# A change to a kernel

A Trainium2 kernel in Tile. Each change is traced through the code before it is run; then its result is given, and at the end why.

## The inputs

From the reference program:

~~~python
D_MODEL = 1024
BATCH = 1
SEQ = 256
DEPTH = 1
N_META = 16
NORM_EPS = 1e-6
HG_HEADS = 8
HG_DK = D_MODEL // HG_HEADS
HG_DV = D_MODEL // HG_HEADS
HG_WIDTH = HG_HEADS * HG_DK
HG_CHUNK = 16
MLA_HEADS = 8
QK_NOPE = 128
QK_ROPE = 64
V_HEAD = 128
Q_LORA = 256
KV_LORA = 256
ROPE_THETA = 10000.0
ATTN_BLOCK = 128
FFN_HIDDEN = ((8 * D_MODEL + 3 * 256 - 1) // (3 * 256)) * 256
IN_SIZES = (HG_WIDTH, HG_WIDTH, HG_WIDTH, HG_WIDTH,
            Q_LORA, KV_LORA, QK_ROPE,
            D_MODEL, D_MODEL)
IN_COLS = sum(IN_SIZES)
DEPTH_2 = 2
D_MIX = D_MODEL
D_CONV = D_MIX // 2
CONV_WIDTH = 31
N_HEADS = 8
HEAD_DIM = 64
D_ATTN = N_HEADS * HEAD_DIM
N_IDX_HEADS = 8
IDX_DIM = 64
TOPK_MAX = 256
Q_BLOCK = 64
POS_BLOCK = 128
LN_EPS = 1e-5
IDX_SCALE = IDX_DIM ** -0.5
IDX_W_SCALE = N_IDX_HEADS ** -0.5
DEEPNORM_ALPHA = (2.0 * DEPTH_2) ** 0.25
DEEPNORM_BETA = (8.0 * DEPTH_2) ** -0.25
D_IN = sum(IN_SIZES_2)
_drawn_inputs = setup_inputs
def setup_inputs(seed=0):
    out = dict(first_inputs(seed))
    for name, value in second_inputs(seed + 1).items():
        if name != "x":
            out[name + "_2"] = value
    return out
def setup_inputs(seed=0):
    import zlib
    import numpy as np
    out = dict(_drawn_inputs(seed))
    spreads = {}
    factors = {'b_gate': 6.228,
     'lb_logits': 2.87,
     'q_a_norm_g': 4.014,
     'kv_a_norm_g': 3.595,
     'ffn_post_g': 2.691,
     'conv_b_2': 8.0,
     'conv_ln_g_2': 8.0,
     'conv_ln_b_2': 8.0,
     'post_ln_g_2': 3.706,
     'post_ln_b_2': 4.009}
    for name, (base, spread) in spreads.items():
        noise = np.random.default_rng([zlib.crc32(name.encode()), seed]).standard_normal(out[name].shape)
        drawn = base * np.exp(spread * noise) if base else spread * noise
        out[name] = __import__('jax').numpy.asarray(drawn.astype(out[name].dtype))
    for name, factor in factors.items():
        out[name] = (out[name] * factor).astype(out[name].dtype)
    return out
~~~

## The kernel

This version passes the check below. Parts that the changes do not touch are left out, as marked.

~~~python
import math
from contextlib import ExitStack
import numpy as np
import concourse.bass as bass
import concourse.tile as tile
from concourse import mybir
from concourse._compat import with_exitstack
F32 = mybir.dt.float32
F32R = mybir.dt.float32r
BF16 = mybir.dt.bfloat16
I32 = mybir.dt.int32
AF = mybir.ActivationFunctionType
ALU = mybir.AluOpType
AX = mybir.AxisListType
PSUM = bass.MemoryType.PSUM
P = 128
D = 1024
KD = D // P
NM = 16
S = 256
L = NM + S
NH = 8
FH = 2816
KF = FH // P
DIN2 = 4168
CW = 31
PADW = CW - 1
UW = PADW + L + 2
NDVE = 1
ORDER = [4, 6, 0, 2]
TOPK = min(256, L // 4)
EPS = 1e-6
LN_EPS = 1e-5
ALPHA = 4.0 ** 0.25
NEG = -1e30
MARK = -3.4e38
BIGV = 3.0e38
W1 = NM + P
XC = ((NM, P), (NM + P, P))
C_ID = 0
C_B1 = C_ID + 128
C_B2 = C_B1 + W1
C_COS = C_B2 + L
C_SIN = C_COS + L
C_HM = C_SIN + L
C_BM = C_HM + 8
C_DL = C_BM + 16
C_END = C_DL + 32
LEVELS = (0, 1, 2, 4, 8, 16)
PR = {}
_r = 0
for _n, _c in (("mix_pre", 8), ("lb", 16), ("b_gate", 16), ("hg_norm", 1), ("qa", 2), ("kva", 2), ("ffn_pre", 8),
               ("conv_b", 8), ("ln_g", 8), ("ln_b", 8), ("post_g", 16), ("post_b", 16)):
    PR[_n] = _r
    _r += _c
NPR = _r
PARAMS = (("mix_pre", "mix_pre_g"), ("lb", "lb_logits"), ("b_gate", "b_gate"), ("hg_norm", "hg_norm_g"),
          ("qa", "q_a_norm_g"), ("kva", "kv_a_norm_g"), ("ffn_pre", "ffn_pre_g"), ("conv_b", "conv_b_2"),
          ("ln_g", "conv_ln_g_2"), ("ln_b", "conv_ln_b_2"), ("post_g", "post_ln_g_2"), ("post_b", "post_ln_b_2"))
C_CW = NPR
C_WV = C_CW + 2 * 4 * CW
C_PRM = C_WV + 2 * P
def weight_plan():
    def by_cols(name, layer, starts, width=P):
        return [(name, layer, ((c, c + width),), 0, KD) for c in starts]
    def by_rows(name, layer, kt):
        return [(name, layer, ((hf * 512, hf * 512 + 512),), k, 2) for hf in range(2) for k in range(0, kt, 2)]
    p = by_cols("w_in", 0, list(range(0, 4608, P)) + list(range(4672, 6720, P))) + by_cols("w_in", 0, [4608], 64)
    p += [("w_kv_b", 0, ((512 * i, 512 * i + 512),), 0, 2) for i in range(4)]
# ... lines 70 to 74 left out
    for l in range(2):
        p += by_cols("w_in_2", l, range(0, 4096, P)) + by_cols("w_in_2", l, [4096], 72) + by_rows("w_out_2", l, KD)
    return p
def chunk_size(ch):
    return P * ch[4] * sum(b - a for a, b in ch[2])
def pack_weights(inputs):
    parts = []
    for name, layer, cols, k0, kn in weight_plan():
        w = inputs[name][layer][k0 * P:(k0 + kn) * P]
        w = np.concatenate([w[:, a:b] for a, b in cols], axis=1) if len(cols) > 1 else w[:, cols[0][0]:cols[0][1]]
        parts.append(w.reshape(kn, P, -1).transpose(1, 0, 2).reshape(-1))
    return np.concatenate(parts)
def pack_params(inputs):
    cols = [inputs[src].reshape(-1, P).T for _, src in PARAMS]
    cv = inputs["conv_w_2"]
    cols.append(cv.reshape(2, 4 * CW, P).transpose(2, 0, 1).reshape(P, -1))
    pad = np.concatenate([cv, np.zeros((2, 1, 512), cv.dtype)], axis=1)
    cols.append(pad.reshape(2, 8, 4, 4, 4, 32).transpose(2, 5, 0, 3, 4, 1).reshape(P, -1))
    return np.ascontiguousarray(np.concatenate(cols, axis=1))
def const_tables():
    c = np.zeros((P, C_END), np.float32)
    c[:, C_ID:C_ID + P] = np.eye(P, dtype=np.float32)
    q = np.arange(P)[:, None]
    c[:, C_B1:C_B1 + W1] = np.where(np.arange(W1)[None] <= q + NM, 0.0, NEG)
    c[:, C_B2:C_B2 + L] = np.where(np.arange(L)[None] <= q + W1, 0.0, NEG)
    inv = np.float32(1.0) / (np.float32(10000.0) ** (np.arange(0, 64, 2, dtype=np.float32) / np.float32(64)))
    ang = np.arange(L, dtype=np.float32)[None, :] * inv[:, None].astype(np.float32)
# ... lines 102 to 110 left out
    for i, h in enumerate(LEVELS):
        if h == 0:
            m[:, i] = s == t
        else:
            m[:, i] = (s // (2 * h) == t // (2 * h)) & (s % (2 * h) < h) & (t % (2 * h) >= h)
    return c, m
@with_exitstack
def tile_two_blocks(ctx, tc, a, out, dbg=None):
    nc = tc.nc
    V, A, G, T = nc.vector, nc.scalar, nc.gpsimd, nc.tensor
    cp = ctx.enter_context(tc.tile_pool(name="cp", bufs=1))
    sp = ctx.enter_context(tc.tile_pool(name="sp", bufs=1))
    wp = ctx.enter_context(tc.tile_pool(name="wp", bufs=3))
    tp = ctx.enter_context(tc.tile_pool(name="tp", bufs=2))
    sm = ctx.enter_context(tc.tile_pool(name="sm", bufs=2))
    dp = ctx.enter_context(tc.tile_pool(name="dp", bufs=2, space=bass.MemoryType.DRAM))
    pa = ctx.enter_context(tc.tile_pool(name="pa", bufs=4, space=PSUM))
    pm = ctx.enter_context(tc.tile_pool(name="pm", bufs=4, space=PSUM))
    def big(tag, shape, dt=F32, name=None):
        return sp.tile(shape, dt, tag=tag, name=name or tag)
    def tmp(shape, tag, dt=F32, bufs=None, name=None):
        return tp.tile(shape, dt, tag=tag, name=name or tag, bufs=bufs)
    def psa(name="acc"):
        return pa.tile([P, 512], F32, tag="acc", name=name)
    def psm(name="mis"):
        return pm.tile([P, 512], F32, tag="mis", name=name)
    def dump(name, ap):
        if dbg and name in dbg:
            nc.sync.dma_start(dbg[name], ap)
# ... lines 140 to 142 left out
    idt = cp.tile([P, P], F32, name="idt")
# ... lines 144 to 147 left out
    prm = cp.tile([P, C_PRM], F32, name="prm")
    nc.sync.dma_start(prm[:, :NPR], a["prm"][:, :NPR])
    def par(key, i=0, n=1):
        return prm[:, PR[key] + i:PR[key] + i + n]
    ident = idt
    ones = cp.tile([P, 1], F32, name="ones")
    V.memset(ones, 1.0)
    onesln = cp.tile([P, P], F32, name="onesln")
    V.memset(onesln, 1.0 / 512)
    wrm = cp.tile([P, 1], F32, name="wrm")
    A.activation(wrm, ones, AF.Tanh)
    mhalf = cp.tile([P, 8], F32, name="mhalf")
    G.memset(mhalf, -0.5)
    def rsqrt(x, n):
        y = sm.tile([P, 8], F32, tag="rsq", name="rsq", bufs=4)
        G.tensor_tensor(y[:, :n], x, mhalf[:, :n], op=ALU.pow)
        return y
    def spans(N):
        return [(o, min(P, N - o)) for o in range(0, N, P)]
    def col_sums(acc, N):
        ps = psm("cols")
        for c, (o, n) in enumerate(spans(N)):
            T.matmul(ps[:n, c:c + 1], lhsT=acc[:, o:o + n], rhs=ones[:, 0:1], start=True, stop=True)
        return ps
    def affine_cols(ps, N, mul, add):
        x = sm.tile([P, 4], F32, tag="rsx", name="rsx")
        nfull = N // P
        V.tensor_scalar(x[:, :nfull], ps[:, :nfull], mul, add, op0=ALU.mult, op1=ALU.add)
        nt = nfull
        if N % P:
            V.memset(x[:, nfull:nfull + 1], 1.0)
            V.tensor_scalar(x[:N % P, nfull:nfull + 1], ps[:N % P, nfull:nfull + 1], mul, add, op0=ALU.mult, op1=ALU.add)
            nt += 1
        return x[:, :nt], nt
    def bcast(r, N):
        pr = psm("rb")
        for c, (o, n) in enumerate(spans(N)):
            T.matmul(pr[:, o:o + n], lhsT=r[:n, c:c + 1].broadcast_to([n, P]), rhs=ident[:n, :n], start=True, stop=True)
        return pr
    def rstd_b(acc, N, dim, eps):
        x, nt = affine_cols(col_sums(acc, N), N, 1.0 / dim, eps)
        return bcast(rsqrt(x, nt), N)
    def sumsq_init(acc, src, N):
        A.activation(acc[:, :N], src, AF.Square)
    def sumsq_add(acc, src, N):
        sq = tmp([P, L], "sq")
        A.activation(sq[:, :N], src, AF.Square)
        V.tensor_tensor(acc[:, :N], acc[:, :N], sq[:, :N], op=ALU.add)
    def split(H, Lo, src, scale=None):
        if scale is None:
            A.activation(H, src, AF.Copy)
            V.tensor_tensor(Lo, src, H.bitcast(F32), op=ALU.subtract)
        else:
            A.activation(H, src, AF.Copy, scale=scale)
            V.scalar_tensor_tensor(Lo, src, scale, H.bitcast(F32), op0=ALU.mult, op1=ALU.subtract)
    offs, o = {}, 0
    for ch in weight_plan():
        offs[ch[0], ch[1], ch[2][0][0], ch[3]] = (o, ch)
        o += chunk_size(ch)
    def load_w(name, layer, c0, k0=0):
        o, ch = offs[name, layer, c0, k0]
        n, kt = chunk_size(ch) // P, ch[4]
        raw = wp.tile([P, 1024], F32, tag="wr", name="wr")
        H = wp.tile([P, 1024], F32R, tag="wh", name="wh")
        Lo = wp.tile([P, 1024], F32R, tag="wl", name="wl")
        nc.sync.dma_start(raw[:, :n], a["wpk"][o:o + P * n].rearrange("(p n) -> p n", p=P))
        A.activation(H[:, :n], raw[:, :n], AF.Copy)
        V.tensor_tensor(Lo[:, :n], raw[:, :n], H[:, :n].bitcast(F32), op=ALU.subtract)
        return (H[:, :n].rearrange("p (k m) -> p k m", k=kt), Lo[:, :n].rearrange("p (k m) -> p k m", k=kt))
    def mm3(ps, w, x, start, stop):
        (wH, wL), (xH, xL) = w, x
        T.matmul(ps, lhsT=wH, rhs=xH, start=start, stop=False)
        T.matmul(ps, lhsT=wH, rhs=xL, start=False, stop=False)
        T.matmul(ps, lhsT=wL, rhs=xH, start=False, stop=stop)
    def gemm_tile(w, c0, mc, xk, N):
        ps = psa()
        kt = len(xk)
        H, Lo = load_w(*w, c0)
        for k in range(kt):
            mm3(ps[:mc, :N], (H[:, k], Lo[:, k]), xk[k], k == 0, k == kt - 1)
        return ps[:mc, :N]
    def ktiles(H, Lo, kt, c0, c1):
        return [(H[:, k, c0:c1], Lo[:, k, c0:c1]) for k in range(kt)]
    def mean_sq(src, acc, dim):
        jk = big("s8", [P, D], name="jk")
        A.activation(jk[:src.shape[0], :src.shape[-1]], src, AF.Square, scale=dim ** -0.5, accum_out=acc)
    ms = sm.tile([P, 4], F32, name="ms1")
    V.memset(ms, 1.0)
    xn = big("s10", [P, 2, D], name="xn")
    mn = big("s11", [NM, D], name="mn")
    mean_sq(xtok[:, 0], ms[:, 0:1], D)
    jk1 = big("s9", [P, D], name="jk1")
# ... lines 240 to 249 left out
        pt = psm()
# ... lines 251 to 254 left out
    cst = cp.tile([P, C_END - C_COS], F32, name="cst")
# ... lines 256 to 258 left out
    hm = cst[:, C_HM - C_COS:C_HM - C_COS + 8]
    biasm = cst[:16, C_BM - C_COS:C_BM - C_COS + 16]
    delta = cst[:, C_DL - C_COS:C_DL - C_COS + 32]
    cw = prm[:, C_CW:C_WV].rearrange("p (l t) -> p l t", l=2)
    wv = prm[:, C_WV:].rearrange("p (l j x) -> p l j x", l=2, j=4)
    lb = cp.tile([P, 6, 8], F32, name="lb")
# ... lines 265 to 271 left out
    c1, c0, c1h, nc1h = lb[:, 2], lb[:, 3], lb[:, 4], lb[:, 5]
    V.tensor_scalar(c1, lb[:, 1], -0.5, 0.5, op0=ALU.mult, op1=ALU.add)
    V.tensor_tensor(c0, lb[:, 1], c1, op=ALU.add)
    V.tensor_scalar(c1h, c1, 0.5, None, op0=ALU.mult)
    V.tensor_scalar(nc1h, c1, -0.5, None, op0=ALU.mult)
    hbg = cp.tile([P, 16], F32, name="hbg")
    V.tensor_scalar(hbg, par("b_gate", 0, 16), 0.5, None, op0=ALU.mult)
    gnh = cp.tile([P, 1], F32, name="gnh")
# ... lines 280 to 282 left out
    u_x = ktiles(uH, uL, KD, NM, L)
    def tanh_of(ps, N, bias=0.0):
        t = tmp([P, L], "th", bufs=2)
        A.activation(t[:, :N], ps, AF.Tanh, scale=0.5, bias=bias)
        return t[:, :N]
# ... lines 288 to 291 left out
        ps = gemm_tile(win, 1024 + h * P, P, u_all, L)
# ... lines 293 to 296 left out
        ps = gemm_tile(win, h * P, P, u_x, S)
# ... lines 298 to 306 left out
    identb = cp.tile([P, P], BF16, name="identb")
    V.tensor_copy(identb, ident)
    cbias = cp.tile([P, W1 + L], BF16, name="cbias")
    V.tensor_copy(cbias, cb32)
    bias1, bias2 = cbias[:, :W1], cbias[:, W1:]
    m2T = cp.tile([P, KD, NM], F32, name="m2T")
    pt = psm("m2")
# ... lines 314 to 339 left out
    def q_update(g, h, tot, off):
        gs = slice(4 * g, 4 * g + 4)
        nb = S // (2 * h)
        qv = Qd[:, gs].rearrange("p h (b two s) -> p h b two s", two=2, s=h)[:, :, :, 1]
        tv = tot[:, gs, off:off + 2 * nb].rearrange("p h (b two) -> p h b two", two=2)[:, :, :, 0]
        if h == 1:
            qv = qv[:, :, :, 0]
            V.tensor_tensor(qv, qv, tv, op=ALU.mult)
        else:
            V.tensor_tensor(qv, qv, tv.unsqueeze(3).broadcast_to([P, 4, nb, h]), op=ALU.mult)
# ... lines 350 to 384 left out
        ps = psm("a12")
# ... lines 386 to 392 left out
    ps = psm("amet")
# ... lines 394 to 399 left out
    dump("Amet", Amet)
    def to_tokens(srcT, Vt, g):
        for c, (o, n) in enumerate(XC):
            pt = psm("vtr")
            for j in range(4):
                T.transpose(pt[:, j * P:j * P + P], srcT[:, j, o:o + n], ident)
            A.copy(Vt[:, c, 4 * g:4 * g + 4], pt.rearrange("p (h t) -> p h t", h=4))
    def meta_part(vm, src, g):
        V.tensor_copy(vm[:, 4 * g:4 * g + 4], src[:, :, 0:NM])
    def meta_values(vm, name):
        pt = psm("vmt")
        T.transpose(pt[:, :P], vm, ident)
        Vz = big("vmz", [P, NH, P], name=name)
        V.tensor_tensor(Vz, pt[:, :P].unsqueeze(1).broadcast_to([P, NH, P]),
                        hm.unsqueeze(2).broadcast_to([P, NH, P]), op=ALU.mult)
        return Vz
# ... lines 416 to 419 left out
        ps = gemm_tile(win, 2048 + h * P, P, u_all, L)
# ... lines 421 to 426 left out
    for c in range(2):
        mso = sm.tile([P, 8], F32, tag="mso", name="mso")
# ... lines 429 to 447 left out
    dump("on", on)
    def swap_halves(dst, src):
        for b in range(4):
            s = b ^ 1
            nc.scalar.dma_start(dst[32 * b:32 * b + 32], src[32 * s:32 * s + 32])
    lat = big("s15", [P, 8, L], F32R, name="lat")
    def norm_small(c0, g_key, xk, N, i0):
        raw = tmp([P, 2, L], "x2", name="raw")
        acc = tmp([P, L], "nacc")
# ... lines 457 to 469 left out
    ps = gemm_tile(win, 4608, 64, u_all, L)
# ... lines 471 to 500 left out
    G.memset(qzv[:64, :, 1], 0.0)
    qr = big("rp0", [P, 4, L], name="qr")
    qs = big("rp1", [P, 4, L], name="qs")
    for p2 in range(4):
        H, Lo = load_w("w_q_b", 0, p2 * 384)
        for j in range(2):
            ps = psa()
            for k in range(2):
                mm3(ps[:, :S], (H[:, k, j * P:j * P + P], Lo[:, k, j * P:j * P + P]), cqn[k], k == 0, k == 1)
            A.mul(qn[:, 2 * p2 + j], ps[:, :S], mscale)
        ps = psa()
        for k in range(2):
            mm3(ps[:, :S], (H[:, k, S:384], Lo[:, k, S:384]), cqn[k], k == 0, k == 1)
        A.mul(qr[:, p2, :S], ps[:, :S], mscale)
    swap_halves(qs[:, :, :S], qr[:, :, :S])
    def rope(dst_lo, dst_hi, r, s, W, o):
        cb = cosT[:, o:o + W].unsqueeze(1).broadcast_to([P, 4, W])
        sb = sinT[:, o:o + W].unsqueeze(1).broadcast_to([P, 4, W])
        V.tensor_tensor(r, r, cb, op=ALU.mult)
        G.tensor_tensor(s, s, sb, op=ALU.mult)
        if dst_hi is None:
            V.tensor_tensor(dst_lo, r, s, op=ALU.add)
        else:
            V.tensor_tensor(r, r, s, op=ALU.add)
            A.copy(dst_lo, r[:64])
            A.copy(dst_hi, r[64:])
    rope(qzv[:64, :, 0], qzv[64:, :, 1], qr[:, :, :S], qs[:, :, :S], S, NM)
    def softmax(sc, hd, W, ps, bias):
        T.matmul(ps, lhsT=identb, rhs=bias, start=False, stop=True)
        row = sc[:, hd, :W]
        mx = sm.tile([P, 2], F32, tag="mx", name="mx", bufs=4)
        V.tensor_reduce(mx[:, 0:1], ps, axis=AX.X, op=ALU.max, negate=True)
        A.activation(row, ps, AF.Exp, bias=mx[:, 0:1], accum_out=mx[:, 1:2])
        V.reciprocal(mx[:, 1:2], mx[:, 1:2])
        A.activation(row, row, AF.Copy, scale=mx[:, 1:2])
    P1 = big("s6", [P, NH, W1], name="P1")
    P2 = big("s4", [P, NH, L], name="P2")
    for qt, (pt_, W, bias) in enumerate(((P1, W1, bias1), (P2, L, bias2))):
        for hd in range(NH):
            ps = psm("sc")
            T.matmul(ps[:, :W], lhsT=qn[:, hd, qt * P:qt * P + P], rhs=kn[:, hd, :W], start=True, stop=False)
            T.matmul(ps[:, :W], lhsT=qz[:, hd, qt * P:qt * P + P], rhs=kr[:, :W], start=False, stop=False)
            softmax(pt_, hd, W, ps[:, :W], bias)
    def transpose_p(P1, P2, PTm, mo, PT1, PT2):
        pt = psm("ptm")
        for i, src in enumerate((P1, P2)):
            pmt = tmp([P, NH, NM], "sq", name="pmt")
            A.copy(pmt, src[:, :, 0:NM])
            T.transpose(pt[:, i * P:i * P + P], pmt, ident)
        A.copy(PTm[:, mo:mo + S], pt[:, :S])
        for g in range(2):
            for src, o, dst in ((P1, NM, PT1[:, :, 0:P]), (P2, NM, PT1[:, :, P:S]), (P2, W1, PT2)):
                pt = psm("ptr")
                for j in range(4):
                    T.transpose(pt[:, j * P:j * P + P], src[:, 4 * g + j, o:o + P], ident)
                A.copy(dst[:, 4 * g:4 * g + 4], pt.rearrange("p (h t) -> p h t", h=4))
    PT1 = big("s5", [P, NH, S], name="PT1")
    PT2 = big("s9", [P, NH, P], name="PT2")
    PTm = big("amet", [P, S], name="PTm")
    transpose_p(P1, P2, PTm, 0, PT1, PT2)
    mlH = big("s7", [P, NH, S], F32R, name="mlH")
    mlL = big("s12", [P, NH, S], F32R, name="mlL")
    for hd in range(NH):
        ps = psm("pv")
        T.matmul(ps[:, :S], lhsT=Vl[:, 0, hd], rhs=PT1[:, hd], start=True, stop=False)
        T.matmul(ps[:, P:S], lhsT=Vl[:, 1, hd], rhs=PT2[:, hd], start=False, stop=False)
# ... lines 567 to 571 left out
    for h in range(NH):
        ps = gemm_tile(win, 3072 + h * P, P, u_x, S)
        t = tanh_of(ps, S)
        V.scalar_tensor_tensor(sg[:, h], t, 1.0, ps, op0=ALU.add, op1=ALU.mult)
    hgH = big("s8", [P, NH, S], F32R, name="hgH")
    hgL = big("s10", [P, NH, S], F32R, name="hgL")
    for hd in range(NH):
        pt = psm("otr")
        for c in range(2):
            T.transpose(pt[:, c * P:c * P + P], on[:, c, hd], ident)
        V.tensor_tensor(sg[:, hd], sg[:, hd], pt[:, :S], op=ALU.mult)
        split(hgH[:, hd], hgL[:, hd], sg[:, hd], gnh)
    mix = big("s15", [P, KD, S], name="mix")
    gates = {}
    for j in range(KD):
        ps = gemm_tile(win, 4672 + j * P, P, u_x, S)
        A.activation(mix[:, j], ps, AF.Tanh, scale=0.5, bias=hbg[:, j:j + 1])
    tb = big("s11", [P, KD, S], name="tb")
    for j in range(KD):
        ps = gemm_tile(win, 5696 + j * P, P, u_x, S)
        A.activation(tb[:, j], ps, AF.Tanh, scale=0.5, bias=hbg[:, 8 + j:9 + j])
    hg_k = ktiles(hgH, hgL, KD, 0, S)
    ml_k = ktiles(mlH, mlL, KD, 0, S)
    for j in range(KD):
        ps = gemm_tile(("w_hg_o", 0), j * P, P, hg_k, S)
        V.scalar_tensor_tensor(mix[:, j], mix[:, j], 1.0, ps, op0=ALU.add, op1=ALU.mult)
    mxH = big("s0", [P, KD, S], F32R, name="mxH")
    mxL = big("s1", [P, KD, S], F32R, name="mxL")
    for j in range(KD):
        ps = gemm_tile(("w_mla_o", 0), j * P, P, ml_k, S)
        V.scalar_tensor_tensor(tb[:, j], tb[:, j], 1.0, ps, op0=ALU.add, op1=ALU.mult)
        V.tensor_tensor(mix[:, j], mix[:, j], tb[:, j], op=ALU.add)
        split(mxH[:, j], mxL[:, j], mix[:, j], 0.5)
    dump("mix", mix)
    def gemm_tok(w, xk, hf, meta=None, order=None):
        pss = [psa() for _ in range(2)]
        pme = psm("meta") if meta is not None else None
        kt = len(xk)
        order = order or list(range(0, kt, 2))
        for k0 in order:
            H, Lo = load_w(*w, hf * 512, k0)
            for j in range(2):
# ... lines 614 to 620 left out
                if meta is not None:
                    T.matmul(pme[:48], lhsT=meta[:, k], rhs=H[:, j], start=st, stop=False)
                    T.matmul(pme[:48], lhsT=meta[:, k], rhs=Lo[:, j], start=False, stop=en)
        return pss if meta is None else (pss, pme)
    def row_bcast(rows):
        t = big("s13", [P, 2, D], name="gb")
        for i, row in enumerate(rows):
            nc.sync.dma_start(t[:, i], row.broadcast_to([P, D]))
        return t[:, 0], t[:, 1]
    def rms_residual(w, xk, gb, rpre=None):
        yg = big("s10", [P, 2, D], name="yg")
        mq = sm.tile([P, 2, 2], F32, tag="mq", name="mq")
# ... lines 633 to 638 left out
        m = sm.tile([P, 2], F32, tag="mq2", name="mq2")
# ... lines 640 to 643 left out
        else:
            rr = sm.tile([P, 2], F32, tag="rr", name="rr")
# ... lines 646 to 655 left out
    def feature_major(src, k):
        pt = psm("ftr")
        for c in range(2):
            T.transpose(pt[:, c * P:c * P + P], src[:, c, k * P:k * P + P], ident)
        return pt[:, :S]
    gb, gb_ffn = row_bcast((a["mix_post_g"], a["ffn_post_g"]))
    rms_residual(("w_out", 0), ktiles(mxH, mxL, KD, 0, S), gb)
    fiH = big("s0", [P, KD, S], F32R, name="fiH")
    fiL = big("s1", [P, KD, S], F32R, name="fiL")
    for j in range(KD):
        split(fiH[:, j], fiL[:, j], feature_major(xtok, j), par("ffn_pre", j))
    ms = sm.tile([P, 2], F32, name="ms2")
    for c in range(2):
        mean_sq(xtok[:, c], ms[:, c:c + 1], D)
    V.tensor_scalar(ms, ms, EPS, None, op0=ALU.add)
    r2c = cp.tile([P, 2], F32, name="r2c")
# ... lines 672 to 677 left out
    aT = ["s3", "s4", "s5"], ["s6", "s7", "s8"]
    aH = [big(aT[0][i], [P, min(8, KF - 8 * i), S], F32R, name=f"aH{i}") for i in range(3)]
    aL = [big(aT[1][i], [P, min(8, KF - 8 * i), S], F32R, name=f"aL{i}") for i in range(3)]
    wfi = ("w_ffn_in", 0)
    for j in range(KF):
        ps = gemm_tile(wfi, j * P, P, fi_k, S)
        gt = tmp([P, L], "rl", name="gt")[:, :S]
        V.tensor_tensor(gt, ps, r2b, op=ALU.mult)
        t = tanh_of(gt, S)
        V.scalar_tensor_tensor(gt, t, 1.0, gt, op0=ALU.add, op1=ALU.mult)
        ps = gemm_tile(wfi, FH + j * P, P, fi_k, S)
        V.tensor_tensor(gt, gt, ps, op=ALU.mult)
        split(aH[j // 8][:, j % 8], aL[j // 8][:, j % 8], gt, 0.5)
    rms_residual(("w_ffn_out", 0), [(aH[j // 8][:, j % 8], aL[j // 8][:, j % 8]) for j in range(KF)], gb_ffn, r2c)
    dump("h2", xtok)
    hH = big("s0", [P, KD, L], F32R, name="hH0")
    hL = big("s1", [P, KD, L], F32R, name="hL0")
    split(hH[:, :, :NM], hL[:, :, :NM], m2T)
    for j in range(KD):
        split(hH[:, j, NM:], hL[:, j, NM:], feature_major(xtok, j))
    for l in range(2):
        last = l == 1
        q0 = NM if last else 0
        NQ = L - q0
        w = ("w_in_2", l)
        k_all = ktiles(hH, hL, KD, 0, L)
        k_x = ktiles(hH, hL, KD, NM, L)
        k_q = k_x if last else k_all
        c3 = big("s3", [P, NH * P + 1200], name="c3")
        c6 = big("s6", [P, NH * W1 + 1024], name="c6")
        u2 = big("s7", [P, 4, UW], name="u2")
        G.memset(u2[:, :, :PADW], 0.0)
        G.memset(u2[:, :, PADW + L:], 0.0)
        ud = dp.tile([4 - NDVE, P, UW], F32, name="ud")
        tg = big("kmz", [P, 4, L], name="tg")
        for j in range(4):
            ps = gemm_tile(w, 512 + j * P, P, k_all, L)
            A.activation(tg[:, j], ps, AF.Tanh, scale=0.5)
        for j in range(4):
            ps = gemm_tile(w, j * P, P, k_all, L)
            V.scalar_tensor_tensor(u2[:, j, PADW:PADW + L], tg[:, j], 1.0, ps, op0=ALU.add, op1=ALU.mult)
            if j >= NDVE:
                nc.gpsimd.dma_start(ud[j - NDVE], u2[:, j])
        kw = tmp([P, L], "nacc", name="kw")
        ps = gemm_tile(w, 4096, 72, k_all, L)
        A.copy(kw[:72], ps)
        wiq = sm.tile([P, 2, 8], F32, tag="wiq", name="wiq")
        pt = psm("wit")
        for t, (o, n) in enumerate(XC):
            T.transpose(pt[:, t * 72:t * 72 + 72], kw[:72, o:o + n], ident[:72, :72])
        A.mul(wiq, pt[:, :144].rearrange("p (t c) -> p t c", t=2)[:, :, 64:72], 8.0 ** -0.5)
        kis = tmp([P, 2, L], "x2", name="kis")
        A.copy(kis[:64, 0], kw[:64])
        A.copy(kis[64:, 0], kw[:64])
        swap_halves(kis[:, 1], kis[:, 0])
        kir = big("kr", [P, L], name=f"kir{l}")
        V.tensor_tensor(kir, kis[:, 0], cosT, op=ALU.mult)
        V.tensor_tensor(kis[:, 1], kis[:, 1], sinT, op=ALU.mult)
        V.tensor_tensor(kir, kir, kis[:, 1], op=ALU.add)
        def proj4(c0, kt, N, dst, scale=1.0):
            for j in range(4):
                ps = gemm_tile(w, c0 + j * P, P, kt, N)
                A.mul(dst[:, j, :N], ps, scale)
        def zero_pad(z):
            zv = z.rearrange("p (a two) t -> p a two t", two=2)
            G.memset(zv[64:, :, 0], 0.0)
            G.memset(zv[:64, :, 1], 0.0)
            return zv[:64, :, 0], zv[64:, :, 1]
        qiz = big("s5", [P, NH, S], name="qiz")
        zlo, zhi = zero_pad(qiz)
        qr = big("rp0", [P, 4, L], name="qir")
        qs = big("rp1", [P, 4, L], name="qis")
        proj4(3584, k_x, S, qr)
        swap_halves(qs[:, :, :S], qr[:, :, :S])
        rope(zlo, zhi, qr[:, :, :S], qs[:, :, :S], S, NM)
        qz = big("s4", [P, NH, L], name="qz2")
        zlo, zhi = zero_pad(qz[:, :, :NQ])
        qr = big("rp0", [P, 4, L], name="q2r")
        qs = big("rp1", [P, 4, L], name="q2s")
        proj4(1536, k_q, NQ, qr, 0.125)
        swap_halves(qs[:, :, :NQ], qr[:, :, :NQ])
        rope(zlo, zhi, qr[:, :, :NQ], qs[:, :, :NQ], NQ, q0)
        kk = big("s9", [P, 4, L], name="kk")
        qr = big("rp0", [P, 4, L], name="k2r")
        qs = big("rp1", [P, 4, L], name="k2s")
        proj4(2048, k_all, L, qr)
        swap_halves(qs, qr)
        rope(kk, None, qr, qs, L, 0)
        sel = tmp([P, 2, L], "x2", name="sel")
        selb = big("selb", [P, 2, L], BF16, name="selb")
        for t, (W, bias) in enumerate(((W1, bias1), (L, bias2))):
            sc = sel[:, t]
            for hd in range(NH):
                ps = psm("isc")
                T.matmul(ps[:, :W], lhsT=qiz[:, hd, t * P:t * P + P], rhs=kir[:, :W], start=True, stop=True)
                rl = tmp([P, L], "rl")
                A.activation(rl[:, :W], ps[:, :W], AF.Relu, scale=0.125)
                V.scalar_tensor_tensor(sc[:, :W], rl[:, :W], wiq[:, t, hd:hd + 1], bias if hd == 0 else sc[:, :W],
                                       op0=ALU.mult, op1=ALU.add)
            if t == 1:
                dump(f"isc{l}", sc)
            left = TOPK
            while left > 0:
                m8 = sm.tile([P, 8], F32, tag="m8", name="m8")
                V.max(m8, sc[:, :W])
                if left < 8:
                    V.memset(m8[:, left:], BIGV)
                V.match_replace(out=sc[:, :W], in_to_replace=m8, in_values=sc[:, :W], imm_value=MARK)
                left -= 8
            V.tensor_scalar(sc[:, :W], sc[:, :W], 2.0 * NEG, NEG, op0=ALU.is_gt, op1=ALU.mult)
            V.tensor_tensor(selb[:, t, :W], sc[:, :W], bias, op=ALU.add)
        vT = big("hv0", [P, 4, L], name="vT2")
        proj4(2560, k_all, L, vT)
        Vt = big("s13", [P, 2, 4, P], name="Vt2")
        to_tokens(vT, Vt, 0)
        Vm = big("vmz", [P, 4, P], name="Vm2")
        pt = psm("vmt")
        vm4 = tmp([P, P], "sq", name="vm4")
        V.tensor_copy(vm4.rearrange("p (a two s) -> p a two s", a=4, two=2)[:, :, 0], vT[:, :, 0:NM])
        V.tensor_copy(vm4.rearrange("p (a two s) -> p a two s", a=4, two=2)[:, :, 1], vT[:, :, 0:NM])
        T.transpose(pt[:, :P], vm4, ident)
        for a4 in range(4):
            V.tensor_tensor(Vm[:, a4].rearrange("p (two v) -> p two v", two=2), pt[:, :P].rearrange("p (two v) -> p two v", two=2),
                            hm[:, 2 * a4:2 * a4 + 2].unsqueeze(2).broadcast_to([P, 2, 64]), op=ALU.mult)
        def silu2(c0, kt, N, dst):
            for j in range(4):
                ps = gemm_tile(w, c0 + j * P, P, kt, N)
                t = tanh_of(ps, N)
                V.scalar_tensor_tensor(dst[:, j, :N], t, 1.0, ps, op0=ALU.add, op1=ALU.mult)
        gz = big("s11", [P, 2, 4, L], name="gz")
        sza, sz = gz[:, 0], gz[:, 1]
        silu2(3072, k_q, NQ, sza)
        c = big("kmz", [P, 4, L], name="cv")
        u4 = c3[:, NH * P:].rearrange("p (g t) -> p g t", g=4)
        w4 = c6[:, NH * W1:].rearrange("p (g b m) -> p g b m", g=4, b=8)
        UT = NQ + 28
        def conv_pe(j):
            G.tensor_tensor(w4.rearrange("p g b m -> p (g b) m"), wv[:, l, j].unsqueeze(2).broadcast_to([P, 32, 32]),
                            delta.unsqueeze(1).broadcast_to([P, 32, 32]), op=ALU.mult)
            for tau in range(4):
                nc.gpsimd.dma_start(u4[32 * tau:32 * tau + 32, :, :UT],
                                    ud[j - NDVE, :, q0 + tau:q0 + tau + UT].rearrange("(g c) t -> c g t", g=4))
            ps = psa("cvp")
            for b in range(8):
                for g in range(4):
                    T.matmul(ps[32 * g:32 * g + 32, :NQ], lhsT=w4[:, g, b], rhs=u4[:, g, 4 * b:4 * b + NQ],
                             start=b == 0, stop=b == 7)
            A.activation(c[:, j, :NQ], ps[:, :NQ], AF.Identity, bias=par("conv_b", 4 * l + j))
        for j in range(NDVE, 3):
            conv_pe(j)
        PTm = big("amet", [P, L], name="PTm2")
        if not last:
            ps = psm("scm")
            for hd in range(NH):
                T.matmul(ps[:NM, hd * NM:hd * NM + NM], lhsT=qz[:, hd, 0:NM], rhs=kk[:, hd // 2, 0:NM], start=True, stop=True)
            Pm = tmp([NM, NH, NM], "sq", name="pm")
            V.tensor_tensor(Pm, ps[:NM, :P].rearrange("p (h s) -> p h s", h=NH),
                            biasm.unsqueeze(1).broadcast_to([NM, NH, NM]), op=ALU.add)
            mm_ = sm.tile([NM, 2, NH], F32, tag="mm_", name="mm_")
            V.tensor_reduce(mm_[:, 0], Pm, axis=AX.X, op=ALU.max)
            V.tensor_tensor(Pm, Pm, mm_[:, 0].unsqueeze(2).broadcast_to([NM, NH, NM]), op=ALU.subtract)
            A.activation(Pm, Pm, AF.Exp)
            V.tensor_reduce(mm_[:, 1], Pm, axis=AX.X, op=ALU.add)
            V.reciprocal(mm_[:, 1], mm_[:, 1])
            V.tensor_tensor(Pm, Pm, mm_[:, 1].unsqueeze(2).broadcast_to([NM, NH, NM]), op=ALU.mult)
            pt = psm("pmt")
            T.transpose(pt[:, :NM], Pm, ident[:NM, :NM])
            A.copy(PTm[:, :NM], pt[:, :NM])
        P1 = c6[:, :NH * W1].rearrange("p (h k) -> p h k", h=NH)
        P2 = big("s8", [P, NH, L], name="P22")
        for t, (pp, W) in enumerate(((P1, W1), (P2, L))):
            for hd in range(NH):
                ps = psm("sc")
                qo = (NM - q0) + t * P
                T.matmul(ps[:, :W], lhsT=qz[:, hd, qo:qo + P], rhs=kk[:, hd // 2, :W], start=True, stop=False)
                softmax(pp, hd, W, ps[:, :W], selb[:, t, :W])
        PT1 = big("s5", [P, NH, S], name="PT12")
        PT2 = c3[:, :NH * P].rearrange("p (h k) -> p h k", h=NH)
        transpose_p(P1, P2, PTm, NM, PT1, PT2)
        yH = big("s12", [P, KD, L], F32R, name=f"yH{l}")
        yL = big("s15", [P, KD, L], F32R, name=f"yL{l}")
        for a4 in range(4):
            ps = psm("pv")
            T.matmul(ps[:, q0:L], lhsT=Vm[:, a4], rhs=PTm[:, q0:L], start=True, stop=False)
            for j in range(2):
                hd = 2 * a4 + j
                T.matmul(ps[64 * j:64 * j + 64, W1:L], lhsT=Vt[:, 1, a4, 64 * j:64 * j + 64], rhs=PT2[:, hd], start=False, stop=False)
                T.matmul(ps[64 * j:64 * j + 64, NM:L], lhsT=Vt[:, 0, a4, 64 * j:64 * j + 64], rhs=PT1[:, hd], start=False, stop=True)
            V.tensor_tensor(sza[:, a4, :NQ], sza[:, a4, :NQ], ps[:, q0:L], op=ALU.mult)
            split(yH[:, 4 + a4, :NQ], yL[:, 4 + a4, :NQ], sza[:, a4, :NQ], 0.5)
        silu2(1024, k_q, NQ, sz)
        conv_pe(3)
        for j in range(NDVE):
            V.tensor_scalar(c[:, j, :NQ], u2[:, j, q0:q0 + NQ], cw[:, l, j:j + 1], par("conv_b", 4 * l + j), op0=ALU.mult, op1=ALU.add)
            for tap in range(1, CW):
                V.scalar_tensor_tensor(c[:, j, :NQ], u2[:, j, q0 + tap:q0 + tap + NQ], cw[:, l, 4 * tap + j:4 * tap + j + 1],
                                       c[:, j, :NQ], op0=ALU.mult, op1=ALU.add)
        dump(f"cv{l}", c)
        acc = tmp([P, L], "nacc")
        V.tensor_tensor(acc[:, :NQ], c[:, 0, :NQ], c[:, 1, :NQ], op=ALU.add)
        for j in (2, 3):
            V.tensor_tensor(acc[:, :NQ], acc[:, :NQ], c[:, j, :NQ], op=ALU.add)
        pmu = psm("mu")
        T.matmul(pmu[:, :NQ], lhsT=onesln, rhs=acc[:, :NQ], start=True, stop=True)
        acc = tmp([P, L], "nacc")
        for j in range(4):
            V.tensor_tensor(c[:, j, :NQ], c[:, j, :NQ], pmu[:, :NQ], op=ALU.subtract)
            (sumsq_init if j == 0 else sumsq_add)(acc, c[:, j, :NQ], NQ)
        rb = rstd_b(acc, NQ, 512, LN_EPS)
        for j in range(4):
            V.scalar_tensor_tensor(c[:, j, :NQ], c[:, j, :NQ], par("ln_g", 4 * l + j), rb[:, :NQ], op0=ALU.mult, op1=ALU.mult)
            A.activation(c[:, j, :NQ], c[:, j, :NQ], AF.Identity, bias=par("ln_b", 4 * l + j))
            t = tanh_of(c[:, j, :NQ], NQ)
            V.scalar_tensor_tensor(c[:, j, :NQ], t, 1.0, c[:, j, :NQ], op0=ALU.add, op1=ALU.mult)
            V.tensor_tensor(c[:, j, :NQ], c[:, j, :NQ], sz[:, j, :NQ], op=ALU.mult)
            split(yH[:, j, :NQ], yL[:, j, :NQ], c[:, j, :NQ], 0.25)
        dump(f"y{l}", yH.bitcast(F32))
        gb, bb = row_bcast((a["post_ln_g_2"][l:l + 1], a["post_ln_b_2"][l:l + 1]))
        xo = NM - q0
        y_k = ktiles(yH, yL, KD, xo, NQ)
        w2 = ("w_out_2", l)
        n = big("s10", [P, 2, D], name="n")
        bst = sm.tile([P, 3, 2, 6], F32, tag="bst", name="bst")
        mv = sm.tile([P, 3, 4], F32, tag="mv", name="mv")
        meta = None
        if not last:
            meta = big("s6", [P, KD, 48], F32R, name="ym")
            nm = big("s11", [NM, D], name="nm")
            mtok2 = big("s4", [NM, D], name="mtok2")
            nc.sync.dma_start(mtok2, a["meta_tokens_2"])
            A.copy(meta[:, :, 0:NM], yH[:, :, 0:NM].bitcast(F32))
            A.copy(meta[:, :, NM:32], yH[:, :, 0:NM].bitcast(F32))
            A.copy(meta[:, :, 32:48], yL[:, :, 0:NM].bitcast(F32))
        for hf in range(2):
            sl = slice(hf * 512, hf * 512 + 512)
            res = gemm_tok(w2, y_k, hf, meta, ORDER)
            pss = res if last else res[0]
            for c in range(2):
# ... lines 916 to 927 left out
        if not last:
# ... lines 929 to 935 left out
            for j in range(KD):
                pt = psm("ftr")
                T.transpose(pt[:, :NM], nm[:, j * P:j * P + P], ident[:NM, :NM])
                for c, (o, m) in enumerate(XC):
                    T.transpose(pt[:, o:o + m], n[:, c, j * P:j * P + P], ident)
                hf32 = tmp([P, L], "rl", name="hf32")
                V.tensor_scalar(hf32, pt[:, :L], par("post_g", 8 * l + j), par("post_b", 8 * l + j), op0=ALU.mult, op1=ALU.add)
                split(hH[:, j], hL[:, j], hf32)
            for c in range(2):
# ... lines 945 to 954 left out
_RAW = ['x', 'meta_tokens', 'meta_tokens_2', 'mix_post_g', 'ffn_post_g', 'post_ln_g_2', 'post_ln_b_2']
def given_arrays(inputs):
    inputs = {k: np.asarray(v) for k, v in inputs.items()}
    given = {name: np.ascontiguousarray(inputs[name]) for name in _RAW}
    given["wpk"] = pack_weights(inputs)
    given["prm"] = pack_params(inputs)
    given["cst"], given["msk"] = const_tables()
    return given
def kernel(**inputs):
    import concourse.bacc as _bacc
# ... lines 965 to 967 left out
    for name, arr in given_arrays(inputs).items():
        arrays[f"in_{name}_dram"] = arr
        args[name] = nc.dram_tensor(f"in_{name}_dram", arr.shape, mybir.dt.from_np(arr.dtype), kind="ExternalInput").ap()
    out = nc.dram_tensor("out_0_dram", (1, S, D), F32, kind="ExternalOutput").ap()
    with tile.TileContext(nc, schedule_with_timeline_sim=True) as tc:
        tile_two_blocks(tc, args, out)
    r = _run(nc, [arrays], core_ids=[0])
    return r.results[0]["out_0_dram"]
~~~

## The check

Each version is built for the chip and then run in the instruction-level simulator with its race detector on. The run must end, and the outputs must be finite and agree with the reference within bounds. A version can fail by a data race, a semaphore race, a deadlock, NaN or inf, wrong values, a read of memory that it has not written, or a refusal by the build. The simulator fills memory that was never written with NaN and refuses most reads of bytes that still belong to an earlier tile. Tile gives a tile its slot at its first write; tiles of one tag take their slots in the order in which the code first writes them, while other ready work may be reordered; a deadlock over slots is found when the kernel is built.

## Change 1, to the kernel above

~~~diff
--- before.py
+++ after.py
@@ -26,8 +26,8 @@
 CW = 31
 PADW = CW - 1
 UW = PADW + L + 2
-NDVE = 1
-ORDER = [4, 6, 0, 2]
+NDVE = 2
+ORDER = [0,2,4,6]
 TOPK = min(256, L // 4)
 EPS = 1e-6
 LN_EPS = 1e-5
@@ -705,6 +705,39 @@
         k_q = k_x if last else k_all
         c3 = big("s3", [P, NH * P + 1200], name="c3")
         c6 = big("s6", [P, NH * W1 + 1024], name="c6")
+        def proj4(c0, kt, N, dst, scale=1.0):
+            for j in range(4):
+                ps = gemm_tile(w, c0 + j * P, P, kt, N)
+                A.mul(dst[:, j, :N], ps, scale)
+        def zero_pad(z):
+            zv = z.rearrange("p (a two) t -> p a two t", two=2)
+            G.memset(zv[64:, :, 0], 0.0)
+            G.memset(zv[:64, :, 1], 0.0)
+            return zv[:64, :, 0], zv[64:, :, 1]
+        def silu2(c0, kt, N, dst):
+            for j in range(4):
+                ps = gemm_tile(w, c0 + j * P, P, kt, N)
+                t = tanh_of(ps, N)
+                V.scalar_tensor_tensor(dst[:, j, :N], t, 1.0, ps, op0=ALU.add, op1=ALU.mult)
+        u4 = c3[:, NH * P:].rearrange("p (g t) -> p g t", g=4)
+        w4 = c6[:, NH * W1:].rearrange("p (g b m) -> p g b m", g=4, b=8)
+        UT = NQ + 28
+        def conv_pe(j):
+            G.tensor_tensor(w4.rearrange("p g b m -> p (g b) m"), wv[:, l, j].unsqueeze(2).broadcast_to([P, 32, 32]),
+                            delta.unsqueeze(1).broadcast_to([P, 32, 32]), op=ALU.mult)
+            for tau in range(4):
+                nc.gpsimd.dma_start(u4[32 * tau:32 * tau + 32, :, :UT],
+                                    ud[j - NDVE, :, q0 + tau:q0 + tau + UT].rearrange("(g c) t -> c g t", g=4))
+            ps = psa("cvp")
+            for b in range(8):
+                for g in range(4):
+                    T.matmul(ps[32 * g:32 * g + 32, :NQ], lhsT=w4[:, g, b], rhs=u4[:, g, 4 * b:4 * b + NQ],
+                             start=b == 0, stop=b == 7)
+            A.activation(c[:, j, :NQ], ps[:, :NQ], AF.Identity, bias=par("conv_b", 4 * l + j))
+        yH = big("s12", [P, KD, L], F32R, name=f"yH{l}")
+        yL = big("s15", [P, KD, L], F32R, name=f"yL{l}")
+        gz = big("s11", [P, 2, 4, L], name="gz")
+        sza, sz = gz[:, 0], gz[:, 1]
         u2 = big("s7", [P, 4, UW], name="u2")
         G.memset(u2[:, :, :PADW], 0.0)
         G.memset(u2[:, :, PADW + L:], 0.0)
@@ -718,6 +751,7 @@
             V.scalar_tensor_tensor(u2[:, j, PADW:PADW + L], tg[:, j], 1.0, ps, op0=ALU.add, op1=ALU.mult)
             if j >= NDVE:
                 nc.gpsimd.dma_start(ud[j - NDVE], u2[:, j])
+        c = big("kmz", [P, 4, L], name="cv")
         kw = tmp([P, L], "nacc", name="kw")
         ps = gemm_tile(w, 4096, 72, k_all, L)
         A.copy(kw[:72], ps)
@@ -734,15 +768,6 @@
         V.tensor_tensor(kir, kis[:, 0], cosT, op=ALU.mult)
         V.tensor_tensor(kis[:, 1], kis[:, 1], sinT, op=ALU.mult)
         V.tensor_tensor(kir, kir, kis[:, 1], op=ALU.add)
-        def proj4(c0, kt, N, dst, scale=1.0):
-            for j in range(4):
-                ps = gemm_tile(w, c0 + j * P, P, kt, N)
-                A.mul(dst[:, j, :N], ps, scale)
-        def zero_pad(z):
-            zv = z.rearrange("p (a two) t -> p a two t", two=2)
-            G.memset(zv[64:, :, 0], 0.0)
-            G.memset(zv[:64, :, 1], 0.0)
-            return zv[:64, :, 0], zv[64:, :, 1]
         qiz = big("s5", [P, NH, S], name="qiz")
         zlo, zhi = zero_pad(qiz)
         qr = big("rp0", [P, 4, L], name="qir")
@@ -750,6 +775,19 @@
         proj4(3584, k_x, S, qr)
         swap_halves(qs[:, :, :S], qr[:, :, :S])
         rope(zlo, zhi, qr[:, :, :S], qs[:, :, :S], S, NM)
+        vT = big("hv0", [P, 4, L], name="vT2")
+        proj4(2560, k_all, L, vT)
+        Vt = big("s13", [P, 2, 4, P], name="Vt2")
+        to_tokens(vT, Vt, 0)
+        Vm = big("vmz", [P, 4, P], name="Vm2")
+        pt = psm("vmt")
+        vm4 = tmp([P, P], "sq", name="vm4")
+        V.tensor_copy(vm4.rearrange("p (a two s) -> p a two s", a=4, two=2)[:, :, 0], vT[:, :, 0:NM])
+        V.tensor_copy(vm4.rearrange("p (a two s) -> p a two s", a=4, two=2)[:, :, 1], vT[:, :, 0:NM])
+        T.transpose(pt[:, :P], vm4, ident)
+        for a4 in range(4):
+            V.tensor_tensor(Vm[:, a4].rearrange("p (two v) -> p two v", two=2), pt[:, :P].rearrange("p (two v) -> p two v", two=2),
+                            hm[:, 2 * a4:2 * a4 + 2].unsqueeze(2).broadcast_to([P, 2, 64]), op=ALU.mult)
         qz = big("s4", [P, NH, L], name="qz2")
         zlo, zhi = zero_pad(qz[:, :, :NQ])
         qr = big("rp0", [P, 4, L], name="q2r")
@@ -757,12 +795,8 @@
         proj4(1536, k_q, NQ, qr, 0.125)
         swap_halves(qs[:, :, :NQ], qr[:, :, :NQ])
         rope(zlo, zhi, qr[:, :, :NQ], qs[:, :, :NQ], NQ, q0)
-        kk = big("s9", [P, 4, L], name="kk")
-        qr = big("rp0", [P, 4, L], name="k2r")
-        qs = big("rp1", [P, 4, L], name="k2s")
-        proj4(2048, k_all, L, qr)
-        swap_halves(qs, qr)
-        rope(kk, None, qr, qs, L, 0)
+        conv_pe(2)
+        silu2(1024, k_q, NQ, sz)
         sel = tmp([P, 2, L], "x2", name="sel")
         selb = big("selb", [P, 2, L], BF16, name="selb")
         for t, (W, bias) in enumerate(((W1, bias1), (L, bias2))):
@@ -786,45 +820,13 @@
                 left -= 8
             V.tensor_scalar(sc[:, :W], sc[:, :W], 2.0 * NEG, NEG, op0=ALU.is_gt, op1=ALU.mult)
             V.tensor_tensor(selb[:, t, :W], sc[:, :W], bias, op=ALU.add)
-        vT = big("hv0", [P, 4, L], name="vT2")
-        proj4(2560, k_all, L, vT)
-        Vt = big("s13", [P, 2, 4, P], name="Vt2")
-        to_tokens(vT, Vt, 0)
-        Vm = big("vmz", [P, 4, P], name="Vm2")
-        pt = psm("vmt")
-        vm4 = tmp([P, P], "sq", name="vm4")
-        V.tensor_copy(vm4.rearrange("p (a two s) -> p a two s", a=4, two=2)[:, :, 0], vT[:, :, 0:NM])
-        V.tensor_copy(vm4.rearrange("p (a two s) -> p a two s", a=4, two=2)[:, :, 1], vT[:, :, 0:NM])
-        T.transpose(pt[:, :P], vm4, ident)
-        for a4 in range(4):
-            V.tensor_tensor(Vm[:, a4].rearrange("p (two v) -> p two v", two=2), pt[:, :P].rearrange("p (two v) -> p two v", two=2),
-                            hm[:, 2 * a4:2 * a4 + 2].unsqueeze(2).broadcast_to([P, 2, 64]), op=ALU.mult)
-        def silu2(c0, kt, N, dst):
-            for j in range(4):
-                ps = gemm_tile(w, c0 + j * P, P, kt, N)
-                t = tanh_of(ps, N)
-                V.scalar_tensor_tensor(dst[:, j, :N], t, 1.0, ps, op0=ALU.add, op1=ALU.mult)
-        gz = big("s11", [P, 2, 4, L], name="gz")
-        sza, sz = gz[:, 0], gz[:, 1]
-        silu2(3072, k_q, NQ, sza)
-        c = big("kmz", [P, 4, L], name="cv")
-        u4 = c3[:, NH * P:].rearrange("p (g t) -> p g t", g=4)
-        w4 = c6[:, NH * W1:].rearrange("p (g b m) -> p g b m", g=4, b=8)
-        UT = NQ + 28
-        def conv_pe(j):
-            G.tensor_tensor(w4.rearrange("p g b m -> p (g b) m"), wv[:, l, j].unsqueeze(2).broadcast_to([P, 32, 32]),
-                            delta.unsqueeze(1).broadcast_to([P, 32, 32]), op=ALU.mult)
-            for tau in range(4):
-                nc.gpsimd.dma_start(u4[32 * tau:32 * tau + 32, :, :UT],
-                                    ud[j - NDVE, :, q0 + tau:q0 + tau + UT].rearrange("(g c) t -> c g t", g=4))
-            ps = psa("cvp")
-            for b in range(8):
-                for g in range(4):
-                    T.matmul(ps[32 * g:32 * g + 32, :NQ], lhsT=w4[:, g, b], rhs=u4[:, g, 4 * b:4 * b + NQ],
-                             start=b == 0, stop=b == 7)
-            A.activation(c[:, j, :NQ], ps[:, :NQ], AF.Identity, bias=par("conv_b", 4 * l + j))
-        for j in range(NDVE, 3):
-            conv_pe(j)
+        kk = big("s9", [P, 4, L], name="kk")
+        qr = big("rp0", [P, 4, L], name="k2r")
+        qs = big("rp1", [P, 4, L], name="k2s")
+        proj4(2048, k_all, L, qr)
+        swap_halves(qs, qr)
+        rope(kk, None, qr, qs, L, 0)
+        conv_pe(3)
         PTm = big("amet", [P, L], name="PTm2")
         if not last:
             ps = psm("scm")
@@ -854,8 +856,7 @@
         PT1 = big("s5", [P, NH, S], name="PT12")
         PT2 = c3[:, :NH * P].rearrange("p (h k) -> p h k", h=NH)
         transpose_p(P1, P2, PTm, NM, PT1, PT2)
-        yH = big("s12", [P, KD, L], F32R, name=f"yH{l}")
-        yL = big("s15", [P, KD, L], F32R, name=f"yL{l}")
+        silu2(3072, k_q, NQ, sza)
         for a4 in range(4):
             ps = psm("pv")
             T.matmul(ps[:, q0:L], lhsT=Vm[:, a4], rhs=PTm[:, q0:L], start=True, stop=False)
@@ -865,8 +866,6 @@
                 T.matmul(ps[64 * j:64 * j + 64, NM:L], lhsT=Vt[:, 0, a4, 64 * j:64 * j + 64], rhs=PT1[:, hd], start=False, stop=True)
             V.tensor_tensor(sza[:, a4, :NQ], sza[:, a4, :NQ], ps[:, q0:L], op=ALU.mult)
             split(yH[:, 4 + a4, :NQ], yL[:, 4 + a4, :NQ], sza[:, a4, :NQ], 0.5)
-        silu2(1024, k_q, NQ, sz)
-        conv_pe(3)
         for j in range(NDVE):
             V.tensor_scalar(c[:, j, :NQ], u2[:, j, q0:q0 + NQ], cw[:, l, j:j + 1], par("conv_b", 4 * l + j), op0=ALU.mult, op1=ALU.add)
             for tap in range(1, CW):
~~~

### Trace

1. Hunks in order.
   - `NDVE` goes 1 to 2. `ORDER` becomes `[0,2,4,6]`.
   - `proj4`, `zero_pad`, `silu2`, `u4`, `w4`, `UT`, `conv_pe`, and the tiles `yH` (s12), `yL` (s15) and `gz` (s11) move to the layer top.
   - `c` (kmz) is named right after the `tg`/`u2` loops.
   - The `vT`/`Vt`/`Vm` block (hv0, s13, vmz, sq, mis) moves between index-query rope and `qz`.
   - The `kk` block (s9, rp0, rp1) moves after selection. `conv_pe(2)` and `silu2(1024)` now precede selection, and `conv_pe(3)` follows `kk`.
   - `silu2(3072)` moves after `transpose_p`. The old late `silu2(1024)` and `conv_pe(3)` go.

2. Does NDVE=2 index correctly? `ud` has shape [2, 128, 304]. The stores are `if j >= NDVE`, so j=2 goes to slot 0 and j=3 to slot 1. `conv_pe(2)` reads `ud[0]` and `conv_pe(3)` reads `ud[1]`. Channels 0 and 1 run on Vector. Each channel is computed once, and no `conv_pe(1)` remains to index -1.

3. Bounds of the window. Layer 0: q0=0, NQ=272, UT=300; tau=3 reads 3..303 of 304. Layer 1: q0=16, NQ=256, UT=284; tau=3 reads 19..303. `u2` is filled at 0..30 by memset, 30..302 by the gate product and 302..304 by memset, so all 304 columns are written. `u4` is 4*300=1200 columns, matching `c3`. `w4` is 4*8*32=1024, matching `c6`. Matmul b=7 reads 28..28+NQ, equal to UT.

4. Vector taps for j=1: `cw[:, l, 4 * tap + j]` goes 1, 5, ..., 121 of 124. `pack_params` reshapes 31x512 to (4*31, 128), whose row 4*tap+j is channel block j of that tap. `u2[:, 1, q0+tap : q0+tap+NQ]` ends at 30+272=302. `u2` keeps its only slot of s7 until these reads, and nothing else in the layer writes s7. Values are sound; operands are fp32 in SBUF.

5. Does late binding of `c` break `conv_pe`? The closure reads `c` when called. After layer 0, `for c in range(2)` leaves an integer, but layer 1 reassigns `c = big("kmz", ...)` before `conv_pe(2)`. Between that line and `conv_pe(3)` only `t`, `hd`, `a4`, `o`, `n` loops run in the outer function; `to_tokens` has its own `c`. `w`, `l`, `ud` are likewise set before the first call. Names resolve to the tile.

6. Tag kmz: `tg[:, 0..3]` is read in the second j loop. `c` is first written in `conv_pe(2)`, afterwards in code. Layer 1's `tg` follows the last `c` read, the final `split` of `c` in layer 0. No crossing.

7. Do early-named tiles seize slots? A slot is taken at first write. `gz` is first written by `silu2(1024)`; in layer 1 that follows every code use of layer 0's `nm` (s11). `sza` is filled before its product with `ps`. `yH`/`yL` are first written at the pv split, as before. `c3`/`c6` are first written by `conv_pe(2)`; in layer 1 the older `meta` (s6) has had its reads in `gemm_tok`.

8. Moved blocks, one slot each. rp0/rp1: qir, q2r, k2r, each consumed by its `rope` before the next. `kk` in s9 is written before `scm` and `sc` read it. s13: layer 0's `gb` is consumed before layer 1's `Vt`; `Vt`'s last read precedes the layer's `row_bcast`. `qiz` (s5) is read in selection, before `PT1`. In "sq" (2 slots), `vm4` is consumed by its transpose at once. `sel` follows `kis` in "x2", and `kis` ended with `kir`. No tile has a reader beyond the successor that needs its slot, so no slot cycle is visible.

9. `conv_pe(3)` rewrites `u4`/`w4` read by `conv_pe(2)`: the overlap is in the same named tiles, hence tracked. `P1` and `PT2` use disjoint columns of `c6` and `c3`. DRAM `ud` store and load are accesses of one pool tile, also tracked.

10. PSUM: `conv_pe` has four output quadrants, each group starting at b=0. The Trainium skill's PSUM page puts the zero region at bank times written quadrants, so the g groups do not clear one another. Each g starts once and accumulates seven times.

11. `ORDER`: `y_k` tiles 0..7 are all written before `gemm_tok` in code, in either order. The st/en lines are partly left out; the other callers take ascending `list(range(0, kt, 2))`, the same sequence as the new ORDER for kt=8. `k0` keys 0, 2, 4, 6 exist in `by_rows`.

12. Space: no SBUF shape grows; DRAM `ud` shrinks. Arithmetic is only a different fp32 accumulation for channel block 1, after selection's inputs are independent of it. The riskiest access is `c[:, j, :NQ]` in `conv_pe(2)`, closed by `c = big("kmz", ...)` after the last `tg` read. No fault was found; a pass is expected.

Verdict before the run: it passes the check (chance of passing: 91 in 100).

### Result

The version passed the check.

## Why change 1 passed

A near version read memory that it had not written, or went out of bounds:

~~~text
RuntimeError: Attempt to read data for sbuf tensor gz_5821 (id: 683) accessed memory that's potentially conflicting with
  - tb_2778 (line 130, id: 307)
~~~

From that version to this one:

~~~diff
--- before.py
+++ after.py
@@ -27,5 +27,5 @@
 PADW = CW - 1
 UW = PADW + L + 2
-NDVE = 1
+NDVE = 2
 ORDER = [0,2,4,6]
 TOPK = min(256, L // 4)
@@ -720,6 +720,4 @@
                 t = tanh_of(ps, N)
                 V.scalar_tensor_tensor(dst[:, j, :N], t, 1.0, ps, op0=ALU.add, op1=ALU.mult)
-        gz = big("s11", [P, 2, 4, L], name="gz")
-        sza, sz = gz[:, 0], gz[:, 1]
         u4 = c3[:, NH * P:].rearrange("p (g t) -> p g t", g=4)
         w4 = c6[:, NH * W1:].rearrange("p (g b m) -> p g b m", g=4, b=8)
@@ -739,4 +737,6 @@
         yH = big("s12", [P, KD, L], F32R, name=f"yH{l}")
         yL = big("s15", [P, KD, L], F32R, name=f"yL{l}")
+        gz = big("s11", [P, 2, 4, L], name="gz")
+        sza, sz = gz[:, 0], gz[:, 1]
         u2 = big("s7", [P, 4, UW], name="u2")
         G.memset(u2[:, :, :PADW], 0.0)
@@ -776,5 +776,4 @@
         swap_halves(qs[:, :, :S], qr[:, :, :S])
         rope(zlo, zhi, qr[:, :, :S], qs[:, :, :S], S, NM)
-        conv_pe(1)
         vT = big("hv0", [P, 4, L], name="vT2")
         proj4(2560, k_all, L, vT)
@@ -790,5 +789,4 @@
             V.tensor_tensor(Vm[:, a4].rearrange("p (two v) -> p two v", two=2), pt[:, :P].rearrange("p (two v) -> p two v", two=2),
                             hm[:, 2 * a4:2 * a4 + 2].unsqueeze(2).broadcast_to([P, 2, 64]), op=ALU.mult)
-        conv_pe(2)
         qz = big("s4", [P, NH, L], name="qz2")
         zlo, zhi = zero_pad(qz[:, :, :NQ])
@@ -798,5 +796,5 @@
         swap_halves(qs[:, :, :NQ], qr[:, :, :NQ])
         rope(zlo, zhi, qr[:, :, :NQ], qs[:, :, :NQ], NQ, q0)
-        conv_pe(3)
+        conv_pe(2)
         silu2(1024, k_q, NQ, sz)
         sel = tmp([P, 2, L], "x2", name="sel")
@@ -829,4 +827,5 @@
         swap_halves(qs, qr)
         rope(kk, None, qr, qs, L, 0)
+        conv_pe(3)
         PTm = big("amet", [P, L], name="PTm2")
         if not last:
@@ -858,4 +857,5 @@
         PT2 = c3[:, :NH * P].rearrange("p (h k) -> p h k", h=NH)
         transpose_p(P1, P2, PTm, NM, PT1, PT2)
+        silu2(3072, k_q, NQ, sza)
         for a4 in range(4):
             ps = psm("pv")
@@ -867,5 +867,4 @@
             V.tensor_tensor(sza[:, a4, :NQ], sza[:, a4, :NQ], ps[:, q0:L], op=ALU.mult)
             split(yH[:, 4 + a4, :NQ], yL[:, 4 + a4, :NQ], sza[:, a4, :NQ], 0.5)
-        silu2(3072, k_q, NQ, sza)
         for j in range(NDVE):
             V.tensor_scalar(c[:, j, :NQ], u2[:, j, q0:q0 + NQ], cw[:, l, j:j + 1], par("conv_b", 4 * l + j), op0=ALU.mult, op1=ALU.add)
~~~

The easiest place to break is `gz`, whose one tile holds both `sza` and `sz`. `silu2(1024, k_q, NQ, sz)` is its first writer and takes the s11 slot, but it fills only the second half. The pv loop then runs `V.tensor_tensor(sza[:, a4, :NQ], sza[:, a4, :NQ], ps[:, q0:L], op=ALU.mult)`, which reads the first half. `silu2(3072, k_q, NQ, sza)` stands just before that loop and writes all four `sza` blocks over the same `:NQ` columns.

In the near version that call stands after the loop. The product is then the first access to `sza`, and it reads bytes last written by `tb`, also on tag s11. The message names this pair: a read of `gz_5821` against `tb_2778`. That it is the `sza` product in layer 0 is likely; the message does not name the instruction.

The rule comes from the check: most reads of bytes that still belong to an earlier tile are refused. Tile orders the conflicting accesses it sees in code order, so it cannot move a producer ahead of a reader that the code places first.

The two-channel split also holds: `ud[j - NDVE]` maps 2 and 3 to slots 0 and 1, and `for j in range(NDVE)` covers 0 and 1.

The trace in hindsight. Step 7 decided it: "`sza` is filled before its product with `ps`".

False: step 12, "only a different fp32 accumulation for channel block 1". `ORDER` also reorders the `w_out_2` sums, from 4, 6, 0, 2 to 0, 2, 4, 6. Also false there, selection's inputs "are independent of it": layer 0's block 1 feeds `hH`, and so layer 1's selection. Step 5, "only `t`, `hd`, `a4`, `o`, `n` loops": `W` and `bias` are loop names too, harmlessly.

Step 12 ranks `c` riskiest, though the near version broke at `sza`. Step 11 on the other callers and st/en, and step 8 on the last `gb` use, rest on left-out lines. The pass settles slots, DRAM bounds and value drift in the build and the simulator; a chip was not run.

To carry over. When calls that fill halves of one tile are moved apart, check each half separately for a writer that precedes its first in-place read. A first write to the other half gives the tile its slot but leaves this half holding an earlier tile's bytes.
